# A change to a kernel

A Trainium2 kernel in raw Bass. Each change is traced through the code before it is run; then its result is given, and at the end why.

## The inputs

From the reference program:

~~~python
D_MODEL = 1024
BATCH = 1
SEQ = 256
DEPTH = 1
CHUNK = 64
Q_BLOCK = 128
SB_HEADS = 8
SB_HEAD_DIM = 64
SB_WIDTH = SB_HEADS * SB_HEAD_DIM
RW_HEADS = 8
RW_HEAD_DIM = 64
RW_WIDTH = RW_HEADS * RW_HEAD_DIM
W_LORA = 64
A_LORA = 64
G_LORA = 128
GN_EPS = RW_HEAD_DIM * 1e-5
N_BRANCH = 2
SB_COLS = 3 * SB_WIDTH
RW_COLS = 3 * RW_WIDTH + W_LORA + A_LORA + G_LORA
GATE_COLS = N_BRANCH * D_MODEL
IN_COLS = SB_COLS + RW_COLS + GATE_COLS
D_FF = ((8 * D_MODEL + 3 * 256 - 1) // (3 * 256)) * 256
RMS_EPS = 1e-6
MEM_LEN = 256
ATT_WIDTH = D_MODEL // 2
HEAD_DIM = 64
N_ATT_HEADS = ATT_WIDTH // HEAD_DIM
CONV_WIDTH = D_MODEL - ATT_WIDTH
CONV_K = 3
DILATED_PATTERNS = ((128, 1), (512, 4), (2048, 16))
N_MEM_HEADS = 4
MEM_HEAD_DIM = D_MODEL // N_MEM_HEADS
D_FF_2 = 4 * D_MODEL
NORM_EPS = 1e-6
NEG_INF = -1e30
IN_COLS_2 = 3 * ATT_WIDTH + 3 * CONV_WIDTH
_drawn_inputs = setup_inputs
def setup_inputs(seed=0):
    out = dict(first_inputs(seed))
    for name, value in second_inputs(seed + 1).items():
        if name != "x":
            out[name + "_2"] = value
    return out
def setup_inputs(seed=0):
    import zlib
    import numpy as np
    out = dict(_drawn_inputs(seed))
    spreads = {}
    factors = {'lnx_b': 4.558,
     'g_mix_2': 6.088,
     'g_attn_out_2': 8.0,
     'g_conv_out_2': 8.0,
     'g_xattn_2': 8.0,
     'g_mem_2': 8.0,
     'g_mlp_2': 7.439,
     'g_final_2': 2.725}
    for name, (base, spread) in spreads.items():
        noise = np.random.default_rng([zlib.crc32(name.encode()), seed]).standard_normal(out[name].shape)
        drawn = base * np.exp(spread * noise) if base else spread * noise
        out[name] = __import__('jax').numpy.asarray(drawn.astype(out[name].dtype))
    for name, factor in factors.items():
        out[name] = (out[name] * factor).astype(out[name].dtype)
    return out
~~~

## The kernel

This version passes the check below. Parts that the changes do not touch are left out, as marked.

~~~python
import concourse.bass as bass
from concourse import mybir
from contextlib import ExitStack
import numpy as np
P = 128
SEQ = 256
NT = SEQ // P
D = 1024
KD = D // P
HW = 512
NPAIR = HW // P
HD = 64
# ... lines 13 to 21 left out
RING = 3
UNIT = 2048
# ... lines 24 to 33 left out
def shape_constants():
# ... lines 35 to 56 left out
    ks = np.concatenate([(i < t), (i + P < t[:, P:])], 1)
# ... lines 58 to 70 left out
def block_kernel(nc, A, out, dbg=None):
# ... lines 72 to 79 left out
    with ctx:
# ... lines 81 to 83 left out
        def sem(name):
            if name not in sems:
                sems[name] = ctx.enter_context(nc.semaphore(name))
            return sems[name]
# ... lines 88 to 94 left out
        XR = 85
        xres = at("xres", XR, [P, NT, D])
        A0 = 93
        xh = at("xh", A0, [P, KD, SEQ], f32r)
        xl = at("xl", A0 + 8, [P, KD, SEQ], f32r)
# ... lines 100 to 103 left out
        xn = at("xn", W + 24, [P, NT, D])
        rw = at("rw", W + 24, [P, 14, SEQ])
# ... lines 106 to 121 left out
        lora = at("lora", W + 94, [P, HW])
# ... lines 123 to 154 left out
        gfin = at("gfin", W + 46, [P, D])
# ... lines 156 to 203 left out
        def norm_sem(st, what):
            return sem("norm_" + what)
        def nth(st, what, n):
            return sum(EVENTS[what].get(o, 0) for o in ORDER[:ORDER.index(st)]) + n
        PS = ctx.enter_context(nc.psum_tensor("PS", [P, 8 * 512], f32))
# ... lines 209 to 219 left out
        def col(i, n=1):
            return small[:, i:i + n]
        EPS, GEPS = 0, 1
        NORM = {n: 2 + 6 * i for i, n in enumerate(["n1", "p1", "n2", "p2", "n3", "mem", "att", "n4", "n5", "fin"])}
# ... lines 224 to 238 left out
        U_RW = [cols_unit(w_in, RW0 + c) for c in (1536, 512, 768, 0, 256, 1024, 1280)]
# ... lines 240 to 243 left out
        U_SO = [cols_unit(A["w_sb_out"][0], 512 * c, 512) for c in range(2)]
        U_RO = [cols_unit(A["w_rw_out"][0], 512 * c, 512) for c in range(2)]
        U_O = [rows_unit(A["w_o"][0], 2 * i, 2) for i in range(4)]
        U_KM = [cols_unit(w_kv, 0)]
        U_F = {}
        for i in range(FF_CHUNKS + 1):
            if i < FF_CHUNKS:
                U_F["g", i] = cols_unit(A["w_ffn_gate"][0], 256 * i)
                U_F["u", i] = cols_unit(A["w_ffn_up"][0], 256 * i)
            if i:
                U_F["d", i - 1] = rows_unit(A["w_ffn_down"][0], 2 * (i - 1), 2)
# ... lines 255 to 259 left out
        U_VM = [rows_unit(w_kv, 2 * i, 2, D, D) for i in range(4)]
        O2_TILE = (0, 2, 4, 6)
        U_O2 = [rows_unit(A["w_out_2"], k, 2) for k in O2_TILE]
        U_QM = [cols_unit(A["w_q_mem_2"], 256 * c) for c in range(4)]
        U_OM = [rows_unit(A["w_o_mem_2"], 2 * i, 2) for i in range(4)]
        U_M = {}
        for i in range(FF2_CHUNKS + 1):
            if i < FF2_CHUNKS:
                U_M["u", i] = cols_unit(A["w_up_2"], 256 * i)
            if i:
                U_M["d", i - 1] = rows_unit(A["w_down_2"], 2 * (i - 1), 2)
# ... lines 271 to 279 left out
        RW_BANK = [(0, 1, 3)[i % 3] for i in range(len(U_RW))]
        EARLY = {0: UNIT // 4, 1: UNIT // 2}
        block = ctx.enter_context(nc.Block())
        def from_bank(b):
            return lambda f: (b + f // 2, f % 2)
        def with_next(f):
            return f // 2 * 2 + 1
        def alone_last(f):
# ... lines 288 to 299 stand in the diff
                src = src(shift * n)
                if u == 0:
# ... lines 302 to 307 stand in the diff
                sp.dma_start(raw[s][:].rearrange("p (k n) -> p k n", n=width), src).then_inc(raw_loaded[s], 16)
            for u in range(FF_FIRST):
                load(u)
                if u == RING:
                    sp.dma_start(lora[0:HD, :], A["w_up"][0]).then_inc(sem("lora_loaded"), 16)
                    sp.dma_start(lora[HD:P, :], A["a_up"][0]).then_inc(sem("lora_loaded"), 16)
                if u == U_RW[6]:
                    sp.dma_start(cst[:, P:], A["consts"][:, P:]).then_inc(sem("cst_loaded"), 16)
                    sp.dma_start(msk[:], A["masks"]).then_inc(sem("msk_loaded"), 16)
                    sp.dma_start(gup[:], A["g_up"][0]).then_inc(sem("gup_loaded"), 16)
                if u == U_O[1]:
                    sp.wait_ge(sem("rwo"), NT)
                    sp.dma_start(mem[:], A["mem_2"][0].rearrange("(t p) n -> p t n", p=P)).then_inc(sem("mem_loaded"), 16)
                    sp.dma_start(xres[:], A["x"][0].rearrange("(t p) n -> p t n", p=P)).then_inc(sem("x_loaded0"), 16)
                    sp.dma_start(gmix[:], A["norm_mix_post"].rearrange("a n -> (a n)").partition_broadcast(P)).then_inc(sem("gmix_loaded"), 16)
                    sp.dma_start(gffn[:], A["norm_ffn_post"].rearrange("a n -> (a n)").partition_broadcast(P)).then_inc(sem("gffn_loaded"), 16)
                    sp.dma_start(gfin[:], A["g_final_2"].partition_broadcast(P)).then_inc(sem("gfin_loaded"), 16)
            with sp.Fori(0, FF_TURNS) as n:
                for k in range(FF_STEP):
                    load(FF_FIRST + k, n, FF_STEP, 256 * FF_BODY)
            for u in range(FF_FIRST + FF_TURNS * FF_STEP, FF2_FIRST):
                load(u)
            with sp.Fori(0, FF2_TURNS) as n:
                for k in range(FF2_STEP):
# ... lines 332 to 342 stand in the diff
                return nc.tensor.matmul(o, l, r, start=start, stop=stop, **kw)
            def slot(h):
                return 4 * (h % 2) + h // 2
            def split(u, n, later=0):
                if u not in EARLY:
                    pe.wait_ge(sem("unit_split"), u + 1 + later)
                return (whi[u % RING][:].rearrange("p (k n) -> p k n", n=n),
                        wlo[u % RING][:].rearrange("p (k n) -> p k n", n=n))
            def by_feature(u, hi, lo, b, st=None, between=None, later=0, amidst=None):
                n = units[u][1]
                kt = UNIT // n
                wh, wl = split(u, n, later)
                if st and u not in EARLY:
                    for k in range(kt):
                        pe.wait_ge(norm_sem(st, "hi"), nth(st, "hi", k + 1))
                        for f in range(n // P):
                            o = PS[:, b * 512 + f * SEQ:b * 512 + (f + 1) * SEQ]
                            fs = slice(f * P, (f + 1) * P)
                            mm(o, wh[:, k, fs], hi[:, k, :], k == 0 and f == 0, False, skip_group_check=True)
                            mm(o, wl[:, k, fs], hi[:, k, :], False, False, skip_group_check=True)
                        if between and k == 0:
                            between(k)
                        pe.wait_ge(norm_sem(st, "xT"), nth(st, "xT", k + 1))
                        for f in range(n // P):
                            o = PS[:, b * 512 + f * SEQ:b * 512 + (f + 1) * SEQ]
                            last = mm(o, wh[:, k, f * P:(f + 1) * P], lo[:, k, :], False, k == kt - 1, skip_group_check=True)
# ... lines 369 to 391 stand in the diff
                    o = PS[:, b * 512 + f * SEQ:b * 512 + (f + 1) * SEQ]
                    for k in range(kt):
                        if amidst:
                            amidst(f, k)
                        fs = slice(f * P, (f + 1) * P)
                        mm(o, wh[:, k, fs], hi[:, k, :], k == 0, False)
                        mm(o, wh[:, k, fs], lo[:, k, :], False, False)
                        last = mm(o, wl[:, k, fs], hi[:, k, :], False, k == kt - 1)
                    if between and f < n // P - 1:
                        between(f)
                last.then_inc(sem("units_used"), 1)
            def by_token(u, hi, lo, k0, b, first, end, later=0, between=None):
                n = units[u][1]
                kt = UNIT // n
                wh, wl = split(u, n, later)
                nc_ = n // 512
                if end:
                    steps = [(k, t, c) for t in range(NT) for c in range(nc_) for k in range(kt)]
                else:
                    steps = [(k, t, c) for k in range(kt) for t in range(NT) for c in range(nc_)]
                for k, t, c in steps:
                    ts = slice(t * P, (t + 1) * P)
                    o = bank(b[t * nc_ + c] if isinstance(b, tuple) else b + t * nc_ + c)
                    ns = slice(c * 512, (c + 1) * 512)
                    mm(o, hi[:, k0 + k, ts], wh[:, k, ns], first and k == 0, False)
                    mm(o, hi[:, k0 + k, ts], wl[:, k, ns], False, False)
                    last = mm(o, lo[:, k0 + k, ts], wh[:, k, ns], False, end and k == kt - 1)
                    if end and k == kt - 1 and (t, c) != (NT - 1, nc_ - 1):
                        last.then_inc(sem("part_done"), 1)
                        if between:
                            between(t, c)
                last.then_inc(sem("units_used"), 1)
            def transpose_scaled(st, src, nf, b):
                for t in range(NT):
                    pe.wait_ge(norm_sem(st, "dg"), nth(st, "dg", t + 1))
# ... lines 427 to 431 left out
            def turn_in(st, src, t, f, place):
                b, c = place(f)
                o = b * 512 + c * SEQ + t * P
                last = nc.tensor.transpose(PS[:, o:o + P], src[:, t, f * P:(f + 1) * P], C("ident"))
                if t == NT - 1:
                    last.then_inc(norm_sem(st, "T"), 1)
            def transpose_in(st, src, b, ready):
                for t in range(NT):
                    for f in range(KD):
                        if f % 4 == 0:
                            ready(t, f // 4)
                        turn_in(st, src, t, f, lambda f: (b + f // 2, f % 2))
            def row_ready(st, t, c):
                pe.wait_ge(norm_sem(st, "x"), nth(st, "x", 2 * t + c + 1))
            def keys_around(st, u):
                def amidst(f, k):
                    if f == 1 and k in (0, 4):
                        for g in range(KD):
                            if g % 4 == 0:
                                row_ready(st, k // 4, g // 4)
                            turn_in(st, xres, k // 4, g, paired)
                by_feature(u, memh, meml, 3, amidst=amidst)
            def early_rows(st):
                def between(t, c):
                    if (t, c) == (1, 0):
                        row_ready(st, 0, 0)
                        for g in (0, 1, 2, 3):
                            turn_in(st, xres, 0, g, alone)
                        row_ready(st, 0, 1)
                        for g in (4, 5, 6, 7):
                            turn_in(st, xres, 0, g, alone)
                return between
            def late_rows(st):
                row_ready(st, 1, 0)
                for g in (0, 1, 2, 3):
                    turn_in(st, xres, 1, g, alone)
            def last_rows(st):
                row_ready(st, 1, 1)
                for g in (4, 5, 6, 7):
                    turn_in(st, xres, 1, g, alone)
            def scale_row(st, b):
                pe.wait_ge(norm_sem(st, "dg"), nth(st, "dg", 1))
                sts = ("mem", "n2") if st == "n2" else (st,)
                for n, s_ in enumerate(sts):
                    for t in range(NT):
                        last = mm(PS[:, b * 512 + n * SEQ + t * P:b * 512 + n * SEQ + (t + 1) * P], one[:], dg[s_][:, t, :], True, True)
                last.then_inc(norm_sem(st, "row"), 1)
            def turn_over(n):
                for _ in range(n):
                    mm(PS[:, 3 * 512:3 * 512 + P], one[:], one[:], True, True)
# ... lines 482 to 503 stand in the diff
                    pe.wait_ge(sem("cst_loaded"), 16)
                    for j in range(NPAIR):
                        last = mm(PS[0:NH, 4 * 512:4 * 512 + SEQ], C("gather")[:, NH * j:NH * (j + 1)], kq[:, j, :], j == 0,
                                  j == NPAIR - 1)
                    last.then_inc(sem("kk_ss"), 1)
            for i, u in enumerate(U_QK):
                pe.wait_ge(sem("out_evac"), i + 6)
                by_feature(u, xh, xl, (i + 7) % 2)
# ... lines 512 to 517 left out
            for i, u in enumerate(U_V):
                by_token(u, xh, xl, 4 * i, 2, i == 0, i == 1)
                if i == 0:
                    pe.wait_ge(sem("kk_unit"), 1)
                    pe.wait_ge(sem("gup_loaded"), 16)
                    for j in range(NPAIR):
                        mm(PS[:, 4 * 512 + j * SEQ:4 * 512 + (j + 1) * SEQ], gup[:, j * P:(j + 1) * P], rw[:, 13, :], True, True)
# ... lines 525 to 528 left out
            def half(n):
                return slice(HD * n, HD * n + HD)
            def head(h):
                return slice(HD * h, HD * h + HD)
# ... lines 533 to 538 left out
            def pairs(l, r, done, b=2):
                for tt in range(NT):
                    for j in range(NPAIR):
                        for c in range(2):
                            ts = slice(tt * P + c * CHUNK, tt * P + (c + 1) * CHUNK)
# ... lines 544 to 635 left out
            for p_ in range(NPAIR):
# ... lines 637 to 642 left out
                for e in range(2):
                    last = mm(PS[:, (4 + e) * 512 + SEQ:(4 + e) * 512 + 384], sk[half(e), p_, P:SEQ], sq[half(e), p_, P:SEQ], False, True,
                              skip_group_check=True)
# ... lines 646 to 671 left out
            def state_values(g):
                tt, c, x = place(g)
                for j in range(NPAIR):
                    for e in range(2):
                        o = (2 + g % 2) * 512 + j * HD
                        mm(PS[half(e), o:o + HD], kt_[half(c), tt, head(2 * j + e)], vt_[half(c), tt, head(2 * j + e)], j == 0, False,
                           skip_group_check=True)
# ... lines 679 to 699 left out
            def y_state(g):
                tt, c, x = place(g)
                pe.wait_ge(sem("y_values"), tt + 1)
                for j in range(NPAIR):
                    for e in range(2):
                        last = mm(y_at(tt, c, e, j), St[half(e), g, j, :], eP[half(e), j, g * CHUNK:(g + 1) * CHUNK], False, False,
                                  skip_group_check=True)
# ... lines 707 to 778 left out
            pe.wait_ge(norm_sem("mem", "xT"), nth("mem", "xT", KD))
# ... lines 780 to 860 left out
            for i, u in enumerate(U_O2):
                if i < 2:
                    pe.wait_ge(norm_sem("att", "xT"), nth("att", "xT", NPAIR))
# ... lines 864 to 909 left out
            by_feature(U_QM[2], xh, xl, 0)
            weights_T(0)
            logits(1)
            by_feature(U_QM[3], xh, xl, 1)
# ... lines 914 to 926 left out
            def mlp(i, n=0):
                later = FF2_STEP * n
                if i < FF2_CHUNKS:
                    if i >= 2:
                        pe.wait_ge(sem("mlp_out"), i - 1 + FF2_BODY * n)
                    by_feature(U_M["u", i], xh, xl, i % 2 if i else 2, None if i else "n5",
                               None if i else lambda k: last_rows("n5"), later)
                    if i == 0:
                        scale_row("n5", 3)
# ... lines 936 to 946 left out
        def _(pool):
# ... lines 948 to 952 left out
                return M(name).unsqueeze(1).broadcast_to([P, 2 * NH, HD])
            pool.wait_ge(sem("pair_ready"), 1)
            nc.gpsimd.tensor_tensor(flat(TT), flat(XT), wide("above1"), ALU.mult).then_inc(sem("tt_masked"), 1)
            pool.wait_ge(sem("pair_ready"), 2)
# ... lines 957 to 962 stand in the diff
            def A_(o, i, f, **kw):
                return nc.scalar.activation(o, i, f, **kw)
            def link(ins):
                chain[0] += 1
                ins.then_inc(sem("act_chain"), 1)
                act.wait_ge(sem("act_chain"), chain[0])
            def hi(u, n=0, step=0):
                if u >= NU:
                    return
                act.wait_ge(raw_loaded[u % RING], 16 * (u // RING + 1) + 16 * (step // RING) * n)
                if u >= RING:
                    act.wait_ge(sem("units_used"), u - RING + 1 + step * n)
                A_(whi[u % RING][:], raw[u % RING][:], ACT.Copy).then_inc(sem("hi_done"), 1)
            def after(u):
                hi(u + RING)
                act.wait_ge(sem("units_used"), u + 1)
            def deviation(st, src, ready, width=D):
                c = NORM[st]
                for t in range(NT):
                    ready(t)
                    A_(junk[:, 0:width], src(t), ACT.Square, accum_out=col(c + t)).then_inc(norm_sem(st, "sq"), 1)
                    act.wait_ge(norm_sem(st, "sq"), nth(st, "sq", t + 1))
                    A_(col(c + 2 + t), col(c + t), ACT.Sqrt, scale=1.0 / width, bias=col(EPS)).then_inc(norm_sem(st, "sd"), 1)
# ... lines 986 to 990 left out
            def deviation_halves(st, src, ready):
                c = NORM[st]
                for t in range(NT):
                    ready(t, 0)
                    A_(junk[:, 0:512], src(t, 0), ACT.Square, accum_out=col(c + t)).then_inc(norm_sem(st, "sq"), 1)
                    act.wait_ge(norm_sem(st, "sq"), nth(st, "sq", 2 * t + 1))
                    link(A_(col(SQ2 + t), col(c + t), ACT.Identity, scale=1.0 / D, bias=col(EPS)))
                    ready(t, 1)
                    A_(junk[:, 512:D], src(t, 1), ACT.Square, accum_out=col(c + 4 + t)).then_inc(norm_sem(st, "sq"), 1)
                    act.wait_ge(norm_sem(st, "sq"), nth(st, "sq", 2 * t + 2))
                    A_(col(c + 2 + t), col(c + 4 + t), ACT.Sqrt, scale=1.0 / D, bias=col(SQ2 + t)).then_inc(norm_sem(st, "sd"), 1)
            def squares(st, src, t):
                if t:
                    act.wait_ge(norm_sem(st, "sq"), nth(st, "sq", t))
                A_(junk[:], src, ACT.Square, accum_out=col(NORM[st] + t)).then_inc(norm_sem(st, "sq"), 1)
            def root(st):
                c = NORM[st]
                act.wait_ge(norm_sem(st, "sq"), nth(st, "sq", NT))
                A_(col(c + 2, NT), col(c, NT), ACT.Sqrt, scale=1.0 / D, bias=col(EPS)).then_inc(norm_sem(st, "sd"), 1)
            def row_out(st, dst, b, n=SEQ):
                act.wait_ge(norm_sem(st, "row"), nth(st, "row", 1))
                A_(dst, PS[:, b * 512:b * 512 + n], ACT.Copy).then_inc(norm_sem(st, "rs"), 1)
            def round_T(st, g, dst, f0, fs, place, last_of):
                for f in fs:
                    act.wait_ge(norm_sem(st, "T"), nth(st, "T", last_of(f) + 1))
                    b, c = place(f)
                    A_(dst[:, f0 + f, :], PS[:, b * 512 + c * SEQ:b * 512 + (c + 1) * SEQ], ACT.Copy, scale=par_col(g, f)) \
                        .then_inc(norm_sem(st, "hi"), 1)
            act.dma_start(cst[:, 0:P], A["consts"][:, 0:P]).then_inc(sem("ident_loaded"), 16)
            act.dma_start(par[:], A["params"]).then_inc(sem("par_loaded"), 16)
            nc.scalar.preload_act_table_set("sqrt_and_others")
            act.wait_ge(sem("eps_set"), 1)
            act.wait_ge(sem("par_loaded"), 16)
            def hi_part(u, q):
                w = EARLY[u]
                whole = (q + 1) * w == UNIT
# ... lines 1027 to 1053 stand in the diff
                    for j in range(NPAIR):
                        A_(sg[:, j, :], PS[:, 4 * 512 + j * SEQ:4 * 512 + (j + 1) * SEQ], ACT.Sigmoid, bias=par_col("w0", j))
                    for j in range(NPAIR):
                        last = A_(ag[:, j, :], PS[:, 6 * 512 + j * SEQ:6 * 512 + (j + 1) * SEQ], ACT.Sigmoid, bias=par_col("a0", j))
                    last.then_inc(sem("lora_evac"), 1)
# ... lines 1059 to 1065 left out
            A_(eP[:], cs[:], ACT.Exp, scale=-c0)
            A_(eN[:], cs[:], ACT.Exp, scale=c0)
            A_(eX[:], sg[:], ACT.Exp, scale=-c0).then_inc(sem("decays"), 1)
# ... lines 1069 to 1071 left out
            after(U_V[1])
            act.wait_ge(norm_sem("n1", "dg"), nth("n1", "dg", 1))
            for t in range(NT):
                A_(sv[:, t, :], bank(2 + t), ACT.Copy, scale=col(NORM["n1"] + 4 + t)).then_inc(sem("sv_ready"), 1)
            def bank_pair(dst, given, n_, done):
# ... lines 1077 to 1079 left out
                for n in range(2):
                    last = A_(flat[:, 512 * n:512 * n + 512], bank(2 + n), ACT.Copy)
# ... lines 1082 to 1087 left out
            for p_ in range(NPAIR):
# ... lines 1089 to 1091 left out
                link(A_(st1[:], PS[:, 4 * 512:6 * 512].rearrange("p (e n) -> p e n", e=2)[:, :, 0:384], ACT.Abs))
                link(A_(st1[:], st1[:], ACT.Exp, scale=-1.0))
# ... lines 1094 to 1119 left out
            for j in range(2):
                A_(sboh[:, 2 * j:2 * j + 2, :], bank(6 + j).rearrange("p (f t) -> p f t", f=2), ACT.Copy).then_inc(sem("sbo_hi"), 1)
# ... lines 1122 to 1128 left out
            def y_round(tt):
                act.wait_ge(sem("y_done"), tt + 1)
                A_(rwoh[:, :, tt * P:(tt + 1) * P], yc[:, :, tt * P:(tt + 1) * P], ACT.Copy).then_inc(sem("rwo_hi"), 1)
# ... lines 1132 to 1151 left out
            for i, u in enumerate(U_RO):
                act.wait_ge(sem("merge_sum"), i + 1)
                A_(mh[:, 4 * i:4 * i + 4, :], gates[:, 4 * i:4 * i + 4, :], ACT.Copy).then_inc(sem("merged_hi"), 1)
# ... lines 1155 to 1165 left out
            def pre(st, g, place, last_of, filler=0):
                act.wait_ge(norm_sem(st, "x"), nth(st, "x", 2))
                squares(st, xres[:, 0, :], 0)
                round_T(st, g, xh, 0, range(KD), place, last_of)
                act.wait_ge(norm_sem(st, "x"), nth(st, "x", 4))
# ... lines 1171 to 1181 left out
            def ffn(i, n=0):
# ... lines 1183 to 1191 left out
                A_(fh[i % 2][:].rearrange("p f t -> p (f t)"), fb[i % 2][:], ACT.Copy).then_inc(sem("ff_hi"), 1)
# ... lines 1193 to 1211 left out
            for t in range(NT):
                A_(v2[:, t, :], bank(2 + t), ACT.Copy, scale=col(NORM["n3"] + 4 + t)).then_inc(sem("v2_ready"), 1)
            for i in range(NH + 1):
# ... lines 1215 to 1224 left out
                if 1 <= i <= NH:
# ... lines 1226 to 1229 left out
                    A_(dq[h % 2][:], PS[:, (2 + h % 2) * 512:(2 + h % 2) * 512 + 384], ACT.Copy).then_inc(sem("d_q"), 1)
# ... lines 1231 to 1239 left out
            A_(crs[:], PS[:, 2 * 512:2 * 512 + SEQ], ACT.Sqrt, scale=1.0 / HW, bias=col(EPS)).then_inc(sem("c_sd"), 1)
# ... lines 1241 to 1246 left out
            for j in range(NPAIR):
                act.wait_ge(sem("conv_n"), j + 1)
                A_(m2h[:, 4 + j, :], cv[:, 0, j, :], ACT.Copy).then_inc(sem("conv_hi"), 1)
# ... lines 1250 to 1258 left out
            def exponents(h):
# ... lines 1260 to 1262 left out
                for t in range(NT):
                    A_(mp[h % 2][:, t, :], PS[:, (2 + h % 2) * 512 + t * SEQ:(2 + h % 2) * 512 + (t + 1) * SEQ], ACT.Exp,
                       bias=col(MMX + 2 * h + t), scale=256 ** -0.5, accum_out=col(MSUM + 2 * h + t)) \
                        .then_inc(sem("m_exp"), 1)
            def weights_evac(h):
# ... lines 1268 to 1270 left out
                A_(mq[h % 2][:].rearrange("p m t -> p (m t)"), bank(4 + h % 2), ACT.Copy).then_inc(sem("m_q"), 1)
            def outputs_hi(h):
                act.wait_ge(sem("m_o"), h + 1)
                A_(omh[:, 2 * h:2 * h + 2, :], bank(6 + h % 2).rearrange("p (e t) -> p e t", e=2), ACT.Copy) \
# ... lines 1275 to 1295 left out
            pre("n5", "g_mlp_2", alone, alone_last)
# ... lines 1297 to 1309 left out
            with act.Fori(0, FF2_TURNS) as n:
                for k in range(FF2_BODY):
                    mlp(2 + k, n)
            for i in range(2 + FF2_TURNS * FF2_BODY, FF2_CHUNKS):
# ... lines 1314 to 1319 stand in the diff
            chain = [0]
            def link(ins):
                chain[0] += 1
                ins.then_inc(sem("dve_chain"), 1)
                dve.wait_ge(sem("dve_chain"), chain[0])
            def lo(u, n=0, step=0):
                if u >= NU:
                    return
                dve.wait_ge(sem("hi_done"), u + 1 + step * n)
                V.tensor_tensor(wlo[u % RING][:], raw[u % RING][:], whi[u % RING][:].bitcast(f32), ALU.subtract) \
                    .then_inc(sem("unit_split"), 1)
            def diagonal(st):
                c = NORM[st]
                for t in range(NT):
                    dve.wait_ge(norm_sem(st, "sd"), nth(st, "sd", t + 1))
                    link(V.reciprocal(col(c + 4 + t), col(c + 2 + t)))
                    V.tensor_scalar(dg[st][:, t, :], C("ident"), col(c + 4 + t), None, ALU.mult).then_inc(norm_sem(st, "dg"), 1)
            def inverse(st):
                c = NORM[st]
                dve.wait_ge(norm_sem(st, "sd"), nth(st, "sd", 1))
                link(V.reciprocal(col(c + 4, NT), col(c + 2, NT)))
                for t in range(NT):
                    last = V.tensor_scalar(dg[st][:, t, :], C("ident"), col(c + 4 + t), None, ALU.mult)
                last.then_inc(norm_sem(st, "dg"), 1)
# ... lines 1344 to 1347 left out
            def rest_T(st, g, hi_, lo_, f0, fs, place, last_of):
                for f in fs:
                    dve.wait_ge(norm_sem(st, "hi"), nth(st, "hi", last_of(f) + 1))
                    b, c = place(f)
                    V.scalar_tensor_tensor(out=lo_[:, f0 + f, :], in0=PS[:, b * 512 + c * SEQ:b * 512 + (c + 1) * SEQ],
                                           scalar=par_col(g, f), in1=hi_[:, f0 + f, :].bitcast(f32),
                                           op0=ALU.mult, op1=ALU.subtract).then_inc(norm_sem(st, "xT"), 1)
            V.memset(col(EPS), 1e-6)
            V.memset(col(GEPS), HD * 1e-5).then_inc(sem("eps_set"), 1)
            dve.wait_ge(sem("ident_loaded"), 16)
            dve.wait_ge(sem("par_loaded"), 16)
            def lo_part(u, q):
                w = EARLY[u]
                whole = (q + 1) * w == UNIT
                p_ = slice(q * w, (q + 1) * w)
                dve.wait_ge(sem("hi_done" if whole else f"part_hi{u}"), u + 1 if whole else q + 1)
# ... lines 1364 to 1379 stand in the diff
                dve.wait_ge(sem("units_used"), u + 1)
                if i:
                    dve.wait_ge(sem("mixed"), i)
                V.tensor_tensor(s[:, :, 1:SEQ + 1], two(RW_BANK[i]), spread(rs1[:]), ALU.mult).then_inc(sem("out_evac"), 1)
                dve.wait_ge(sem("out_evac"), i + 1)
                link(V.tensor_tensor(diff[:], s[:, :, 0:SEQ], s[:, :, 1:SEQ + 1], ALU.subtract))
                for f in range(2):
                    r = RW_TILE[i] + f
# ... lines 1388 to 1394 stand in the diff
                        last = V.tensor_scalar(kk[:, j, :], rw[:, 4 + j, :], par_col("k_k", j), None, ALU.mult)
                    link(last)
                    V.tensor_tensor(kq[:], kk[:], kk[:], ALU.mult).then_inc(sem("kk_sq"), 1)
                if i == 4:
# ... lines 1399 to 1402 left out
                    link(last)
                    V.tensor_tensor(sg[:], cs[:], sg[:], ALU.subtract).then_inc(sem("cs"), 1)
                if i == 5:
                    for j in range(NPAIR):
                        link(V.tensor_scalar(eP[:, j, :], ag[:, j, :], 1.0, par_col("k_a", j), ALU.subtract, ALU.mult))
                        last = V.scalar_tensor_tensor(out=rw[:, 4 + j, :], in0=eP[:, j, :], scalar=1.0, in1=rw[:, 4 + j, :],
                                                      op0=ALU.add, op1=ALU.mult)
                    last.then_inc(sem("k_mod"), 1)
                if i == 5:
                    dve.wait_ge(sem("kk_sd"), 1)
                    link(V.tensor_scalar(krs[:], krs[:], 1e-12, None, ALU.max))
                    V.reciprocal(krs[:], krs[:]).then_inc(sem("kk_rs"), 1)
                if i == 6:
                    dve.wait_ge(sem("k_mod"), 1)
                    for j in range(NPAIR):
                        last = V.scalar_tensor_tensor(out=rkk[:, j, :], in0=rw[:, j, :], scalar=par_col("r_k", j),
                                                      in1=rw[:, 4 + j, :], op0=ALU.mult, op1=ALU.mult)
# ... lines 1420 to 1435 left out
            link(V.scalar_tensor_tensor(out=eX[:].rearrange("p j t -> p (j t)"), in0=kk[:].rearrange("p j t -> p (j t)"), scalar=-1.0,
                                        in1=eX[:].rearrange("p j t -> p (j t)"), op0=ALU.mult, op1=ALU.mult))
            link(V.tensor_tensor(kk[:], kk[:], ag[:], ALU.mult))
            queries(2)
            link(V.tensor_tensor(kk[:], kk[:], eN[:], ALU.mult))
            dve.wait_ge(sem("mixed"), 7)
            V.tensor_tensor(eN[:], rw[:, 4:8, :], eN[:], ALU.mult)
            V.tensor_tensor(eP[:], rw[:, 0:4, :], eP[:], ALU.mult).then_inc(sem("rw_pre"), 1)
# ... lines 1444 to 1471 left out
            def joined(v):
                def add(tile, x, second):
                    part = halves(tile[:, x].rearrange("p s t -> p (s t)"), v, second)
# ... lines 1475 to 1538 left out
            def y_inverse(tt):
                dve.wait_ge(sem("y_sd"), tt + 1)
                t = slice(tt * P, (tt + 1) * P)
                V.reciprocal(grs[:, t], grs[:, t]).then_inc(sem("y_rs"), 1)
            def y_scale(tt):
# ... lines 1544 to 1547 left out
                V.tensor_tensor(yc[:, :, t], yc[:, :, t], rw[:, 4:8, t], ALU.add).then_inc(sem("y_done"), 1)
# ... lines 1549 to 1601 left out
            def post(st, gain, loaded, b, then):
# ... lines 1603 to 1605 left out
                for t in range(NT):
                    for c in range(2):
                        h = slice(512 * c, 512 * c + 512)
                        dve.wait_ge(norm_sem(st, "sq"), nth(st, "sq", 2 * t + c + 1))
                        V.tensor_tensor(tmp[:, t, h], bank(b + 2 * t + c), gain[:, h], ALU.mult).then_inc(norm_sem(st, "y"), 1)
                    dve.wait_ge(norm_sem(st, "sd"), nth(st, "sd", t + 1))
                    link(V.reciprocal(col(n + 4 + t), col(n + 2 + t)))
                    dve.wait_ge(norm_sem(st, "y"), nth(st, "y", 2 * t + 2))
# ... lines 1614 to 1617 left out
            def residual(base, u, b, then):
                for t in range(NT):
                    for c in range(2):
                        h = slice(512 * c, 512 * c + 512)
                        part_ready(base, u, t, c)
                        V.tensor_tensor(xres[:, t, h], xres[:, t, h], bank(b + 2 * t + c), ALU.add).then_inc(norm_sem(then, "x"), 1)
# ... lines 1624 to 1640 left out
            dve.wait_ge(norm_sem("n2", "rs"), nth("n2", "rs", 1))
# ... lines 1642 to 1671 left out
            dve.wait_ge(norm_sem("n3", "rs"), nth("n3", "rs", 1))
# ... lines 1673 to 1714 left out
            for t in range(NT):
                V.tensor_tensor(att[:, t, :].rearrange("p (h e) -> p h e", h=NH), bank(6 + t).rearrange("p (h e) -> p h e", h=NH),
                                col(DRL + NH * t, NH).unsqueeze(2).broadcast_to([P, NH, HD]), ALU.mult).then_inc(sem("att_raw"), 1)
# ... lines 1718 to 1742 left out
            dve.wait_ge(norm_sem("n4", "rs"), nth("n4", "rs", 1))
            def head_max(h):
# ... lines 1745 to 1747 left out
                V.tensor_scalar(col(MMX + 2 * h, 2), col(MMX + 2 * h, 2), 256 ** -0.5, None, ALU.mult).then_inc(sem("m_max"), 1)
# ... lines 1749 to 1781 left out
            pre("n5", "g_mlp_2", alone, alone_last, U_OM[3])
            dve.wait_ge(norm_sem("n5", "rs"), nth("n5", "rs", 1))
# ... lines 1784 to 1805 left out
                    mlp(2 + k, n)
            for i in range(2 + FF2_TURNS * FF2_BODY, FF2_CHUNKS):
                mlp(i)
            residual(PART_M, U_M["d", FF2_CHUNKS - 1], 4, "fin")
            c = NORM["fin"]
# ... lines 1811 to 1818 stand in the diff
        "w_ffn_down", "norm_ffn_post", "mem_2", "w_in_2", "w_out_2", "w_q_mem_2", "w_kv_mem_2", "w_o_mem_2", "w_up_2",
        "w_down_2", "g_final_2"]
def kernel(**inputs):
    import numpy as _np
    import concourse.bacc as _bacc
# ... lines 1824 to 1826 left out
    arrays, A = {}, {}
# ... lines 1828 to 1831 left out
    for name, a in given.items():
        arrays[f"in_{name}_dram"] = a
        A[name] = nc.dram_tensor(f"in_{name}_dram", a.shape, _mybir.dt.from_np(a.dtype), kind="ExternalInput").ap()
    out = nc.dram_tensor("out_0_dram", (1, SEQ, D), _mybir.dt.float32, kind="ExternalOutput").ap()
    block_kernel(nc, A, out)
    r = _run(nc, [arrays], core_ids=[0])
    return r.results[0]["out_0_dram"]
~~~

## The check

Each version is built for the chip and then run in the instruction-level simulator with its race detector on. The run must end, and the outputs must be finite and agree with the reference within bounds. A version can fail by a data race, a semaphore race, a deadlock, NaN or inf, wrong values, a read of memory that it has not written, or a refusal by the build. The simulator fills memory that was never written with NaN and refuses most reads of bytes that still belong to an earlier tile.

## Change 1, to the kernel above

~~~diff
--- before.py
+++ after.py
@@ -288,12 +288,16 @@
             return (0, 1, 2, 3, 7, 6, 6, 7)[f]
         def paired(f):
             return (1, 2, 4, 5)[f // 2], f % 2
+        def first(f):
+            return ((4, 0), (5, 0), (6, 0), (7, 0), (1, 0), (2, 0), (2, 1), (1, 1))[f]
         def alone(f):
             return ((4, 0), (5, 0), (6, 0), (7, 0), (0, 0), (1, 0), (1, 1), (0, 1))[f]
         @block.sync
         def _(sp):
-            for t in range(NT):
-                sp.dma_start(xres[:, t, :], A["x"][0, t * P:(t + 1) * P, :]).then_inc(sem(f"x_loaded{t}"), 16)
+            def load_rows(c):
+                h = slice(512 * c, 512 * c + 512)
+                sp.dma_start(xres[:, :, h], A["x"][0, :, h].rearrange("(t p) n -> p t n", p=P)).then_inc(sem(f"x_loaded{c}"), 16)
+            load_rows(0)
             def load(u, n=0, step=0, shift=0):
                 s = u % RING
                 src, width = units[u]
@@ -302,6 +306,8 @@
                     for q in range(4):
                         sp.dma_start(raw[0][:, q * EARLY[0]:(q + 1) * EARLY[0]].rearrange("p (k n) -> p k n", n=width),
                                      src[:, 2 * q:2 * q + 2]).then_inc(sem(f"quarter{q}_loaded") if q < 3 else raw_loaded[0], 16)
+                        if q == 0:
+                            load_rows(1)
                     return
                 if u >= RING:
                     sp.wait_ge(sem("unit_split"), u - RING + 1 + step * n)
@@ -332,11 +338,11 @@
                     load(FF2_FIRST + k, n, FF2_STEP, 256 * FF2_BODY)
             for u in range(FF2_FIRST + FF2_TURNS * FF2_STEP, NU):
                 load(u)
-            for i in range(2 * NT):
-                sp.wait_ge(sem("result"), i + 1)
-                cs_ = slice(512 * (i % 2), 512 * (i % 2) + 512)
-                sp.dma_start(out[0, i // 2 * P:(i // 2 + 1) * P, cs_], xn[:, i // 2, cs_]).then_inc(sem("stored"), 16)
-            sp.wait_ge(sem("stored"), 16 * 2 * NT)
+            for n, (t, c) in enumerate(((0, 0), (0, 1), (1, 1))):
+                sp.wait_ge(sem("result"), n + 1)
+                cs_ = slice(512 * c, 512 * c + 512)
+                sp.dma_start(out[0, t * P:(t + 1) * P, cs_], xn[:, t, cs_]).then_inc(sem("stored"), 16)
+            sp.wait_ge(sem("stored"), 16 * 3)
         @block.tensor
         def _(pe):
             def mm(o, l, r, start, stop, **kw):
@@ -369,23 +375,30 @@
                     last.then_inc(sem("units_used"), 1)
                     return
                 if u in EARLY:
-                    for k in range(kt):
-                        if k * n % EARLY[u] == 0:
-                            part = k * n // EARLY[u] + 1
-                            if between and part > 1:
-                                between(part)
-                            if part * EARLY[u] < UNIT:
-                                pe.wait_ge(sem(f"part_split{u}"), part)
-                            else:
-                                pe.wait_ge(sem("unit_split"), u + 1)
-                        if st:
-                            pe.wait_ge(norm_sem(st, "xT"), nth(st, "xT", max(k + 1, 2)))
-                        for f in range(n // P):
-                            o = PS[:, b * 512 + f * SEQ:b * 512 + (f + 1) * SEQ]
-                            fs = slice(f * P, (f + 1) * P)
-                            mm(o, wh[:, k, fs], hi[:, k, :], k == 0 and f == 0, False, skip_group_check=True)
-                            mm(o, wh[:, k, fs], lo[:, k, :], False, False, skip_group_check=True)
-                            last = mm(o, wl[:, k, fs], hi[:, k, :], False, k == kt - 1, skip_group_check=True)
+                    w = EARLY[u]
+                    for part in range(UNIT // w):
+                        ks = range(part * w // n, (part + 1) * w // n)
+                        if between:
+                            between(part)
+                        if (part + 1) * w < UNIT:
+                            pe.wait_ge(sem(f"part_hi{u}"), part + 1)
+                        else:
+                            pe.wait_ge(sem("hi_done"), u + 1)
+                        for k in ks:
+                            for x_, ready in ((hi, "hi"), (lo, "xT")):
+                                if st:
+                                    pe.wait_ge(norm_sem(st, ready), nth(st, ready, k + 1))
+                                for f in range(n // P):
+                                    mm(PS[:, b * 512 + f * SEQ:b * 512 + (f + 1) * SEQ], wh[:, k, f * P:(f + 1) * P], x_[:, k, :],
+                                       k == 0 and f == 0 and x_ is hi, False, skip_group_check=True)
+                        if (part + 1) * w < UNIT:
+                            pe.wait_ge(sem(f"part_split{u}"), part + 1)
+                        else:
+                            pe.wait_ge(sem("unit_split"), u + 1)
+                        for k in ks:
+                            for f in range(n // P):
+                                last = mm(PS[:, b * 512 + f * SEQ:b * 512 + (f + 1) * SEQ], wl[:, k, f * P:(f + 1) * P], hi[:, k, :],
+                                          False, k == kt - 1, skip_group_check=True)
                     last.then_inc(sem("units_used"), 1)
                     return
                 for f in range(n // P):
@@ -482,22 +495,34 @@
             pe.wait_ge(sem("ones_set"), 1)
             turn_over(9)
             pe.wait_ge(sem("ident_loaded"), 16)
-            transpose_in("n1", xres, 4, lambda t, c: pe.wait_ge(sem(f"x_loaded{t}"), 16))
-            turn_over(6)
+            def first_rows(c):
+                pe.wait_ge(sem(f"x_loaded{c}"), 16)
+                for g in range(4 * c, 4 * c + 4):
+                    for t in range(NT):
+                        turn_in("n1", xres, t, g, first)
+            first_rows(0)
+            turn_over(3)
+            def lora_products():
+                pe.wait_ge(sem("lora_in"), 1)
+                pe.wait_ge(sem("lora_loaded"), 32)
+                for j in range(NPAIR):
+                    mm(PS[:, 4 * 512 + j * SEQ:4 * 512 + (j + 1) * SEQ], lora[0:HD, j * P:(j + 1) * P],
+                       rw[0:HD, 12, :], True, True)
+                for j in range(NPAIR):
+                    last = mm(PS[:, 6 * 512 + j * SEQ:6 * 512 + (j + 1) * SEQ], lora[HD:P, j * P:(j + 1) * P],
+                              rw[HD:P, 12, :], True, True)
+                last.then_inc(sem("lora_out"), 1)
+            def amid_first(i):
+                if i == 0:
+                    return lambda part: first_rows(1) if part == 1 else None
+                if i == 2:
+                    return lambda f: scale_row("n1", 2)
+                if i == 3:
+                    return lambda f: lora_products()
             for i, u in enumerate(U_RW):
                 if i >= 3:
                     pe.wait_ge(sem("out_evac"), i - 2)
-                by_feature(u, xh, xl, RW_BANK[i], None if i else "n1", (lambda part: scale_row("n1", 2)) if i == 1 else None)
-                if i == 2:
-                    pe.wait_ge(sem("lora_in"), 1)
-                    pe.wait_ge(sem("lora_loaded"), 32)
-                    for j in range(NPAIR):
-                        mm(PS[:, 4 * 512 + j * SEQ:4 * 512 + (j + 1) * SEQ], lora[0:HD, j * P:(j + 1) * P],
-                           rw[0:HD, 12, :], True, True)
-                    for j in range(NPAIR):
-                        last = mm(PS[:, 6 * 512 + j * SEQ:6 * 512 + (j + 1) * SEQ], lora[HD:P, j * P:(j + 1) * P],
-                                  rw[HD:P, 12, :], True, True)
-                    last.then_inc(sem("lora_out"), 1)
+                by_feature(u, xh, xl, RW_BANK[i], None if i else "n1", amid_first(i))
                 if i == 4:
                     pe.wait_ge(sem("kk_sq"), 1)
                     pe.wait_ge(sem("lora_evac"), 1)
@@ -957,6 +982,9 @@
             nc.gpsimd.tensor_tensor(flat(Tm), flat(Tm), wide("eye"), ALU.add).then_inc(sem("t_ready"), 1)
             pool.wait_ge(sem("tt_masked"), 1)
             nc.gpsimd.tensor_tensor(flat(TT), flat(TT), wide("eye"), ALU.add).then_inc(sem("tt_ready"), 1)
+            pool.wait_ge(sem("gfin_loaded"), 16)
+            pool.wait_ge(norm_sem("fin", "x"), nth("fin", "x", 3))
+            nc.gpsimd.tensor_tensor(xn[:, 1, 0:512], xres[:, 1, 0:512], gfin[:, 0:512], ALU.mult).then_inc(sem("gained"), 1)
         @block.scalar
         def _(act):
             chain = [0]
@@ -1027,27 +1055,29 @@
                 A_(whi[u][:, q * w:(q + 1) * w], raw[u][:, q * w:(q + 1) * w], ACT.Copy) \
                     .then_inc(sem("hi_done" if whole else f"part_hi{u}"), 1)
             for q in range(4):
-                round_T("n1", "norm_mix_pre", xh, 0, range(2 * q, 2 * q + 2), from_bank(4), with_next)
+                round_T("n1", "norm_mix_pre", xh, 0, range(2 * q, 2 * q + 1 + (q > 0)), first, alone_last)
                 act.wait_ge(sem(f"quarter{q}_loaded") if q < 3 else raw_loaded[0], 16)
                 hi_part(0, q)
+                if q == 0:
+                    round_T("n1", "norm_mix_pre", xh, 0, range(1, 2), first, alone_last)
             act.wait_ge(raw_loaded[1], 16)
             for q in range(2):
                 hi_part(1, q)
+            hi(2)
             for t in range(NT):
-                act.wait_ge(sem(f"x_loaded{t}"), 16)
                 squares("n1", xres[:, t, :], t)
             root("n1")
-            for u in range(2, RING):
-                hi(u)
+            hi(3)
             row_out("n1", rs1[:], 2)
             nc.scalar.preload_act_table_set("sigmoid_and_others")
             for i, u in enumerate(U_RW):
-                if i != 1:
-                    after(u)
-                else:
+                if i == 0:
+                    hi(4)
+                elif i == 1:
                     act.wait_ge(sem("mixed"), 1)
                     A_(rw[0:HD, 12, :], rw[0:HD, 12, :], ACT.Tanh)
                     A_(rw[:, 13, :], rw[:, 13, :], ACT.Sigmoid).then_inc(sem("lora_in"), 1)
+                else:
                     after(u)
                 if i == 3:
                     act.wait_ge(sem("lora_out"), 1)
@@ -1314,6 +1344,12 @@
                 mlp(i)
             deviation_halves("fin", lambda t, h: xres[:, t, 512 * h:512 * h + 512],
                              lambda t, h: act.wait_ge(norm_sem("fin", "x"), nth("fin", "x", 2 * t + h + 1)))
+            act.wait_ge(sem("gained"), 1)
+            act.wait_ge(sem("last_scale"), 1)
+            A_(xn[:, 1, 0:512], xn[:, 1, 0:512], ACT.Copy, scale=col(NORM["fin"] + 5)).then_inc(sem("result_act"), 1)
+            act.wait_ge(sem("result_act"), 1)
+            act.dma_start(out[0, P:SEQ, 0:512], xn[:, 1, 0:512]).then_inc(sem("stored_act"), 16)
+            act.wait_ge(sem("stored_act"), 16)
         @block.vector
         def _(dve):
             V = nc.vector
@@ -1364,16 +1400,16 @@
                 V.tensor_tensor(wlo[u][:, p_], raw[u][:, p_], whi[u][:, p_].bitcast(f32), ALU.subtract) \
                     .then_inc(sem("unit_split" if whole else f"part_split{u}"), 1)
             for q in range(4):
-                rest_T("n1", "norm_mix_pre", xh, xl, 0, range(2 * q, 2 * q + 2), from_bank(4), with_next)
+                rest_T("n1", "norm_mix_pre", xh, xl, 0, range(2 * q, 2 * q + 2), first, alone_last)
                 lo_part(0, q)
             for q in range(2):
                 lo_part(1, q)
+            lo(2)
             inverse("n1")
             for i in range(2):
                 last = V.memset(stg[i][:, :, 0:1], 0.0)
             link(last)
-            for u in range(2, RING):
-                lo(u)
+            lo(3)
             dve.wait_ge(norm_sem("n1", "rs"), nth("n1", "rs", 1))
             for i, u in enumerate(U_RW):
                 s = stg[i % 2]
@@ -1388,7 +1424,8 @@
                     last = V.scalar_tensor_tensor(out=rw[:, r, :], in0=diff[:, f, :], scalar=par_col("mu_rw", r),
                                                   in1=s[:, f, 1:SEQ + 1], op0=ALU.mult, op1=ALU.add)
                 last.then_inc(sem("mixed"), 1)
-                lo(u + RING)
+                if i != 2:
+                    lo(u + RING + (i < 2))
                 if i == 2:
                     dve.wait_ge(sem("mixed"), 3)
                     for j in range(NPAIR):
@@ -1811,8 +1848,13 @@
             dve.wait_ge(sem("gfin_loaded"), 16)
             for t in range(NT):
                 dve.wait_ge(norm_sem("fin", "sd"), nth("fin", "sd", t + 1))
-                link(V.reciprocal(col(c + 4 + t), col(c + 2 + t)))
-                for h in (slice(0, 512), slice(512, D)):
+                last = V.reciprocal(col(c + 4 + t), col(c + 2 + t))
+                if t:
+                    last.then_inc(sem("last_scale"), 1)
+                    dve.wait_ge(sem("last_scale"), 1)
+                else:
+                    link(last)
+                for h in (slice(0, 512), slice(512, D))[t:]:
                     V.scalar_tensor_tensor(out=xn[:, t, h], in0=xres[:, t, h], scalar=col(c + 4 + t), in1=gfin[:, h],
                                            op0=ALU.mult, op1=ALU.mult).then_inc(sem("result"), 1)
 _INS = ["x", "w_in", "w_up", "a_up", "g_up", "w_sb_out", "w_rw_out", "w_o", "norm_mix_post", "w_ffn_gate", "w_ffn_up",
~~~

### Trace

1. Hunks in order.
 - `first(f)` is new: banks 4, 5, 6, 7 for f0..3, then (1,0), (2,0), (2,1), (1,1).
 - `load_rows(c)` fills `xres` by column half on `x_loaded0` / `x_loaded1`. The second half goes out after quarter 0 of unit 0.
 - The SP result stores drop to three; (t=1, c=0) moves to ACT.
 - The `by_feature` EARLY branch waits separately for hi and lo of both operands.
 - PE prologue: `first_rows`, `lora_products` and `amid_first` reorder the work. `scale_row("n1", 2)` moves from unit 1 into unit 2, and the lora products move into unit 3.
 - Pool: a new product into `xn[:, 1, 0:512]`, semaphore `gained`.
 - ACT: rounding order, `hi(2)` / `hi(3)` / `hi(4)` placement, a final scale and a DMA.
 - DVE: `lo` placement and `last_scale`; the last slice of the output is shortened.

2. Row loads. Each source is `A["x"][0, :, h]` viewed as p t n = [128, 2, 512], which matches `xres[:, :, h]`. Partitions are in dim 0 on the SBUF side, and the halves are disjoint. `first_rows(0)` reads features 0..3 = columns 0..511 of both t after `x_loaded0` ≥ 16. `first_rows(1)` reads 512..1023 after `x_loaded1` ≥ 16. The coverage is exact.

3. ACT lost its `x_loaded` waits before `squares("n1", ...)`. Does anything order those reads? Before them ACT ran `round_T` for f4, where `alone_last(4)` = 7 demands T ≥ 8. T 8 comes from f7's t=1 transpose, issued after PE waited on both loads. MATMULs complete in program order by the Trainium skill's TensorE page, so the whole of `xres` is ordered before the squares.

4. PSUM of the transposes. f4 and f7 share bank 1, while f5 and f6 share bank 2. ACT reads f4 after T ≥ 8, when PE has left banks 1 and 2. The DVE waits for hi ≥ `alone_last(f)+1`: f4 and f7 need 8, f5 and f6 need 7. So it enters bank 1 only after ACT's f7, and bank 2 only after ACT's f6. Banks 4..7 hold one feature each, where T ≥ f+1 and hi ≥ f+1 suffice. The ACT order is f0, hi_part(0,0), f1, f2, f3, and so on, so hi counts match feature numbers. No two engines meet in a bank.

5. Unit 0: w=512, n=256, so the parts hold k = {0,1}, {2,3}, {4,5}, {6,7}. Part 0 waits `part_hi0` ≥ 1, then hi ≥ 1, xT ≥ 1, hi ≥ 2, xT ≥ 2, then `part_split0` ≥ 1. DVE does f0, f1, then `lo_part(0,0)`, and none of that needs PE beyond `first_rows(0)`. Can part 1 block? `between(1)` runs `first_rows(1)`, which waits only for a DMA. ACT's f4 then has its T 8. xT ≥ 5 needs hi ≥ 8, reached after quarter 2 loads, with no PE step in between. Part 3 uses `hi_done` ≥ 1 and `unit_split` ≥ 1. The chain is acyclic.

6. Accumulation. Start is true only for k=0, f=0, `x_ is hi`. That clears bank 0's bits, and f=1 columns overwrite on their first write. The hi·hi, hi·lo and lo·hi products are each issued once per k and f. The transposes between parts write banks 1 and 2, not bank 0. The sum stays the same apart from its order.

7. Unit 1 starts bank 1. Are the DVE reads of f4 and f7 over? Unit 0's k=7 waited xT ≥ 8, so yes. Part 0 of unit 1 waits `part_hi1` ≥ 1, then `part_split1` ≥ 1; part 1 waits `hi_done` ≥ 2 and `unit_split` ≥ 2. Each has its increment in `hi_part` / `lo_part`.

8. Unit 2, bank 3: `unit_split` ≥ 3 comes from `lo(2)`, now before `inverse("n1")`, fed by `hi(2)` before the squares. Only `turn_over` used bank 3 earlier, on PE. In the general path `between(f)` fires once, at f=0, since n//P = 2. `scale_row` waits dg: DVE `inverse` needs sd from ACT `root`, and ACT gets there without PE's unit 2. Bank 2 was drained at xT 8. ACT `hi(3)` waits `units_used` ≥ 1, already met, then `row_out` runs.

9. Unit split counts. ACT issues hi 2, 3, 4 (i=0), none at i=1, 5 (i=2), 6 (i=3). DVE issues lo 2, 3, then `lo(u + RING + (i < 2))`: 4 (i=0), 5 (i=1), none at i=2, 6 (i=3), 7 (i=4). Every unit occurs once. `hi(4)` needs `units_used` ≥ 2 and `raw_loaded[1]`; SP's load of 4 needs `unit_split` ≥ 2. `lo(5)` at DVE i=1 needs ACT i=2, which first needs `mixed` ≥ 1 (done) and `units_used` ≥ 3. PE reaches that after `scale_row`. No cycle appears.

10. Unit 3 waits `out_evac` ≥ 1. DVE gives it after n1 rs, produced by `row_out` once unit 2's `scale_row` ran. `lora_products` then waits `lora_in`, incremented at ACT i=1, before any wait on unit 3. `lora_loaded` ≥ 32 is issued by SP after load(3). Banks 4..7 are free since xT 8. ACT i=3 runs `after(3)`, needing `units_used` ≥ 4, then `lora_out`; PE passes both. PE i=4 waits `out_evac` ≥ 2, set before DVE blocks in `lo(5)`. Unit 3's completion now also covers the lora reads, so no later user of those bytes is let in sooner through `units_used`.

11. Tail. Pool waits `gfin_loaded` and fin x ≥ 3, i.e. `residual` (1,0), then reads `xres[:, 1, 0:512]` while DVE may write columns 512 up: disjoint. All operands are SBUF, legal for GpSimd. Does `xn[:, 1, 0:512]` alias something PE still reads for (1,1)? `xn` stands at W+24, bytes W+28..W+30 KiB here. The old code wrote row 1 only after sd 2. The MLP buffers' addresses are left out, so this cannot be settled from the printed lines; `gfin` at W+46 is clear of it.

12. ACT waits `gained` and `last_scale`. DVE writes col(c+5) by the reciprocal and increments `last_scale`; ACT uses `NORM["fin"] + 5`, the same column. ACT's own accumulator use of that column ended before sd 2. The Copy with a pointer scale stands elsewhere (`sv`). The result is x·g·scale, as before. `result_act` ≥ 1 comes before the DMA, and `stored_act` ≥ 16 closes it.

13. DVE's `result` gives 2 for t=0 and 1 for t=1, `[t:]` leaving the second half. SP orders (0,0), (0,1), (1,1) and waits 1, 2, 3, then 48. The four output regions are covered once.

14. Weighing: every new wait has one ordered incrementer, the banks are separated, and counts match. The riskiest new access is the early Pool write into `xn` row 1; its data dependence is closed by `nth("fin", "x", 3)`, while its address sharing rests on left-out lines. A pass is forecast, with a data race there as the remaining possibility.

Verdict before the run: it passes the check (chance of passing: 83 in 100).

### Result

The version passed the check. It also gave the right result on a Trainium2 chip.

## Why change 1 passed

A near version failed with a data race:

~~~text
RaceCondition: Single-core race (core 0)
READ(xres_62) without proper synchronization with prior op WRITE(stg0_88) which is DVE instruction #17, but this READ is only synchronized with DVE instructions through #5.
Prior Instruction I-6982 : DVE Memset out=[dt.float32@stg0_88_set:[[514, 128], [257, 2]]] mode=Const constant=0 
Current Instruction I-6061 : ACT Activation out=[dt.float32@junk_122_set:[[1024, 128], [1, 1024]], dt.float32@small_61_set+2:[[128, 128], [1, 1]]] in=[dt.float32@xres_62_set:[[2048, 128], [1, 1024]], 0, 1, 0] func=ActivationFunctionType.Square  update:S[norm_sq]++1
~~~

From that version to this one:

~~~diff
--- before.py
+++ after.py
@@ -1405,9 +1405,9 @@
             for q in range(2):
                 lo_part(1, q)
+            lo(2)
+            inverse("n1")
             for i in range(2):
                 last = V.memset(stg[i][:, :, 0:1], 0.0)
             link(last)
-            lo(2)
-            inverse("n1")
             lo(3)
             dve.wait_ge(norm_sem("n1", "rs"), nth("n1", "rs", 1))
~~~

The easiest place to break was the DVE's early staging memset, `V.memset(stg[i][:, :, 0:1], 0.0)`. The message shows `stg0` overlapping `xres` (the address of `stg` is left out), and ACT still reads all of `xres` in `squares("n1", xres[:, t, :], t)`.

In this version `inverse("n1")` stands before the memset. It waits for `norm_sem(st, "sd")`, which `root` increments only after waiting for both squares. The memset therefore comes after the reads.

The near version puts the memset straight after the `lo_part` calls. Counted from the printed code, the DVE issues two setup memsets, then twelve instructions for unit 0 and two for unit 1. The memset of `stg0` is therefore #17, as the message says.

The message says the Square was synchronized only through #5. That is `lo_part(0, 0)`, likely inherited through PE's wait on `part_split0` before `first_rows(1)` and ACT's wait on the later transposes. Nothing ordered #17 with the Square.

The rule, from the message, is that a write and a read of the same bytes on two engines need a semaphore path. The old kernel also kept `inverse` before the memset. The change adds only `lo(2)` in front and leaves that order intact. The chip run of this version was right; the near version on a chip is not run.

The trace in hindsight. The forecast was right, but the trace missed the real risk: no step names `stg` or its overlap with `xres`. Step 3 checked the squares' reads only against the loads and transposes. Step 8 had the needed link, that `inverse` needs sd from `root`, but used it only against deadlock.

Step 8 is false in "`hi(3)` waits `units_used` ≥ 1, already met": no earlier ACT wait requires unit 0 to have finished. It is reachable, since PE's unit 0 does not need `hi(3)`.

Step 11 rested on left-out addresses for `xn`; the simulator pass shows no race there in the checked program. The counts in steps 4, 5, 9 and 13 hold on recount.

To carry over. When startup work is reordered around a buffer that shares bytes with an input still being read, check that the first write to it, even a one-column memset, follows a wait that the last reader's completion leads to.
